# Router logits accumulated in two column tiles of one PSUM bank, then merged while being turned to token rows

A Trainium2 kernel in Tile, reviewed for correctness before it was run.

## The reference

~~~python
import math
import jax, jax.numpy as jnp
from jax import lax
import numpy as np
D_MODEL = 2048
BATCH = 1
SEQ = 256
DEPTH = 1
MIX_WIDTH = D_MODEL
ATTN_WIDTH = MIX_WIDTH // 2
POOL_WIDTH = MIX_WIDTH - ATTN_WIDTH
N_DIFF_HEADS = 8
DIFF_HEAD_DIM = ATTN_WIDTH // N_DIFF_HEADS // 2
DIFF_V_DIM = 2 * DIFF_HEAD_DIM
POOL_WINDOWS = (2, 4, 8, 16)
N_POOL_GROUPS = len(POOL_WINDOWS)
POOL_GROUP_DIM = POOL_WIDTH // N_POOL_GROUPS
IN_WIDTH = 3 * ATTN_WIDTH + POOL_WIDTH
N_EXPERT_GROUPS = 4
EXPERTS_PER_GROUP = 8
N_EXPERTS = N_EXPERT_GROUPS * EXPERTS_PER_GROUP
TOP_K_FINE = 2
D_FF_EXPERT = D_MODEL // 4
Q_BLOCK = 128
RMS_EPS = 1e-6
NEG_INF = -1e30
kernel_name = "hymba_diffattn_pool_hmoe_block"
def rmsnorm(x, g):
    xf = x.astype(jnp.float32)
    y = xf * lax.rsqrt(jnp.mean(xf * xf, axis=-1, keepdims=True) + RMS_EPS)
    return (y * g.astype(jnp.float32)).astype(x.dtype)
def alibi_slopes(n_heads):
    return jnp.exp2(-8.0 * jnp.arange(1, n_heads + 1, dtype=jnp.float32) / n_heads)
def diff_attention(q, k, v, lam, subln_g, lam_init):
    B, S = q.shape[0], q.shape[1]
    nb = S // Q_BLOCK
    q1 = q[:, :, :, 0].transpose(0, 2, 1, 3)
    q2 = q[:, :, :, 1].transpose(0, 2, 1, 3)
    k1 = k[:, :, :, 0].transpose(0, 2, 1, 3)
    k2 = k[:, :, :, 1].transpose(0, 2, 1, 3)
    vh = v.transpose(0, 2, 1, 3)
    scale = DIFF_HEAD_DIM ** -0.5
    slopes = alibi_slopes(N_DIFF_HEADS)
    key_pos = jnp.arange(S, dtype=jnp.int32)
    def to_blocks(t):
        return t.reshape(B, N_DIFF_HEADS, nb, Q_BLOCK, -1).transpose(2, 0, 1, 3, 4)
    def block(args):
        q1i, q2i, bi = args
        qpos = bi * Q_BLOCK + jnp.arange(Q_BLOCK, dtype=jnp.int32)
        dist = qpos[:, None] - key_pos[None, :]
        bias = jnp.where(dist[None] >= 0,
                         -slopes[:, None, None] * dist[None].astype(jnp.float32),
                         NEG_INF)
        s1 = jnp.einsum('bhqd,bhkd->bhqk', q1i, k1).astype(jnp.float32) * scale + bias
        s2 = jnp.einsum('bhqd,bhkd->bhqk', q2i, k2).astype(jnp.float32) * scale + bias
        a = jax.nn.softmax(s1, axis=-1) - lam * jax.nn.softmax(s2, axis=-1)
        return jnp.einsum('bhqk,bhkv->bhqv', a.astype(vh.dtype), vh)
    out = lax.map(block, (to_blocks(q1), to_blocks(q2), jnp.arange(nb, dtype=jnp.int32)))
    out = out.transpose(1, 2, 0, 3, 4).reshape(B, N_DIFF_HEADS, S, DIFF_V_DIM)
    out = rmsnorm(out, subln_g) * (1.0 - lam_init)
    return out.transpose(0, 2, 1, 3).reshape(B, S, ATTN_WIDTH)
def pool_mixer(u, pool_w, pool_scale):
    B, S = u.shape[0], u.shape[1]
    ug = u.reshape(B, S, N_POOL_GROUPS, POOL_GROUP_DIM)
    pos = jnp.arange(S, dtype=jnp.int32)
    outs = []
    for gi, w in enumerate(POOL_WINDOWS):
        ch = ug[:, :, gi, :].astype(jnp.float32)
        csum = jnp.pad(jnp.cumsum(ch, axis=1), ((0, 0), (1, 0), (0, 0)))
        lag = jnp.pad(csum, ((0, 0), (w - 1, 0), (0, 0)))[:, :S]
        count = jnp.minimum(pos + 1, w).astype(jnp.float32)
        mean = (csum[:, 1:] - lag) / count[None, :, None]
        outs.append(mean - ch)
    pooled = jnp.stack(outs, axis=2).astype(u.dtype)
    mixed = jnp.einsum('bsgc,gce->bsge', pooled, pool_w)
    return mixed.reshape(B, S, POOL_WIDTH) * pool_scale
def hierarchical_moe(xn, w_coarse, b_coarse, w_fine, b_fine, w_gate, w_up, w_down):
    B, S, D = xn.shape
    T = B * S
    xt = xn.reshape(T, D)
    tok = jnp.arange(T, dtype=jnp.int32)
    coarse = jnp.einsum('td,dg->tg', xt, w_coarse).astype(jnp.float32) + b_coarse.astype(jnp.float32)
    gsel = jnp.argmax(coarse, axis=-1)
    p_group = jax.nn.softmax(coarse, axis=-1)[tok, gsel]
    fine = jnp.einsum('td,gde->tge', xt, w_fine).astype(jnp.float32) + b_fine.astype(jnp.float32)[None]
    fine_sel = fine[tok, gsel]
    top_v, top_i = lax.top_k(fine_sel, TOP_K_FINE)
    wts = jax.nn.softmax(top_v, axis=-1) * p_group[:, None]
    eidx = gsel[:, None] * EXPERTS_PER_GROUP + top_i
    combine = jnp.sum(jax.nn.one_hot(eidx, N_EXPERTS, dtype=jnp.float32) * wts[..., None], axis=1)
    combine = combine.astype(xn.dtype)
    y = jnp.zeros((T, D), dtype=xn.dtype)
    for g in range(N_EXPERT_GROUPS):
        sl = slice(g * EXPERTS_PER_GROUP, (g + 1) * EXPERTS_PER_GROUP)
        hg = jnp.einsum('td,edf->tef', xt, w_gate[sl])
        hu = jnp.einsum('td,edf->tef', xt, w_up[sl])
        h = jax.nn.silu(hg) * hu * combine[:, sl, None]
        y = y + jnp.einsum('tef,efd->td', h, w_down[sl])
    return y.reshape(B, S, D)
def setup_inputs(seed: int = 0) -> dict:
    key = jax.random.key(seed)
    ks = jax.random.split(key, 20)
    f32 = jnp.float32
    L, D = DEPTH, D_MODEL
    def nrm(k, shape, scale):
        return jax.random.normal(k, shape, f32) * scale
    return {
        "x": jax.random.normal(ks[0], (BATCH, SEQ, D), f32),
        "norm1_g": 1.0 + nrm(ks[1], (L, D), 0.02),
        "w_in": nrm(ks[2], (L, D, IN_WIDTH), D ** -0.5),
        "lambda_q1": nrm(ks[3], (L, DIFF_HEAD_DIM), 0.1),
        "lambda_k1": nrm(ks[4], (L, DIFF_HEAD_DIM), 0.1),
        "lambda_q2": nrm(ks[5], (L, DIFF_HEAD_DIM), 0.1),
        "lambda_k2": nrm(ks[6], (L, DIFF_HEAD_DIM), 0.1),
        "subln_g": 1.0 + nrm(ks[7], (L, DIFF_V_DIM), 0.02),
        "pool_w": nrm(ks[8], (L, N_POOL_GROUPS, POOL_GROUP_DIM, POOL_GROUP_DIM), POOL_GROUP_DIM ** -0.5),
        "pool_scale": 1.0 + nrm(ks[9], (L, POOL_WIDTH), 0.1),
        "w_out": nrm(ks[10], (L, MIX_WIDTH, D), MIX_WIDTH ** -0.5),
        "norm2_g": 1.0 + nrm(ks[11], (L, D), 0.02),
        "w_coarse": nrm(ks[12], (L, D, N_EXPERT_GROUPS), D ** -0.5),
        "b_coarse": nrm(ks[13], (L, N_EXPERT_GROUPS), 0.01),
        "w_fine": nrm(ks[14], (L, N_EXPERT_GROUPS, D, EXPERTS_PER_GROUP), D ** -0.5),
        "b_fine": nrm(ks[15], (L, N_EXPERT_GROUPS, EXPERTS_PER_GROUP), 0.01),
        "w_gate": nrm(ks[16], (L, N_EXPERTS, D, D_FF_EXPERT), D ** -0.5),
        "w_up": nrm(ks[17], (L, N_EXPERTS, D, D_FF_EXPERT), D ** -0.5),
        "w_down": nrm(ks[18], (L, N_EXPERTS, D_FF_EXPERT, D), D_FF_EXPERT ** -0.5),
        "final_norm_g": 1.0 + nrm(ks[19], (D,), 0.02),
    }
def reference(x, norm1_g, w_in, lambda_q1, lambda_k1, lambda_q2, lambda_k2, subln_g,
              pool_w, pool_scale, w_out, norm2_g, w_coarse, b_coarse, w_fine, b_fine,
              w_gate, w_up, w_down, final_norm_g):
    B, S, D = x.shape
    h = x
    for l in range(DEPTH):
        lam_init = 0.8 - 0.6 * math.exp(-0.3 * l)
        xn = rmsnorm(h, norm1_g[l])
        proj = jnp.einsum('bsd,de->bse', xn, w_in[l])
        q = proj[..., :ATTN_WIDTH].reshape(B, S, N_DIFF_HEADS, 2, DIFF_HEAD_DIM)
        k = proj[..., ATTN_WIDTH:2 * ATTN_WIDTH].reshape(B, S, N_DIFF_HEADS, 2, DIFF_HEAD_DIM)
        v = proj[..., 2 * ATTN_WIDTH:3 * ATTN_WIDTH].reshape(B, S, N_DIFF_HEADS, DIFF_V_DIM)
        u = proj[..., 3 * ATTN_WIDTH:]
        lam = (jnp.exp(jnp.sum(lambda_q1[l].astype(jnp.float32) * lambda_k1[l].astype(jnp.float32)))
               - jnp.exp(jnp.sum(lambda_q2[l].astype(jnp.float32) * lambda_k2[l].astype(jnp.float32)))
               + lam_init)
        attn_out = diff_attention(q, k, v, lam, subln_g[l], lam_init)
        pool_out = pool_mixer(u, pool_w[l], pool_scale[l])
        mixed = jnp.concatenate([attn_out, pool_out], axis=-1)
        h = h + jnp.einsum('bsm,md->bsd', mixed, w_out[l])
        hn = rmsnorm(h, norm2_g[l])
        h = h + hierarchical_moe(hn, w_coarse[l], b_coarse[l], w_fine[l], b_fine[l],
                                 w_gate[l], w_up[l], w_down[l])
    return rmsnorm(h, final_norm_g)
_drawn_inputs = setup_inputs
def setup_inputs(seed=0):
    import zlib
    import numpy as np
    out = dict(_drawn_inputs(seed))
    spreads = {}
    factors = {'lambda_q2': 54.732,
     'subln_g': 3.14,
     'b_coarse': 30.129,
     'b_fine': 13.991,
     'final_norm_g': 8.466,
     'norm2_g': 3.24}
    for name, (base, spread) in spreads.items():
        noise = np.random.default_rng([zlib.crc32(name.encode()), seed]).standard_normal(out[name].shape)
        drawn = base * np.exp(spread * noise) if base else spread * noise
        out[name] = __import__('jax').numpy.asarray(drawn.astype(out[name].dtype))
    for name, factor in factors.items():
        out[name] = (out[name] * factor).astype(out[name].dtype)
    return out
~~~

## The kernel before

This version passed the check below.

Parts that the change does not touch are left out, as marked.

~~~python
import math
from contextlib import ExitStack
import concourse.bass as bass
import concourse.tile as tile
from concourse import mybir
from concourse.masks import make_identity
from concourse._compat import with_exitstack
F32 = mybir.dt.float32
F32R = mybir.dt.float32r
BF16 = mybir.dt.bfloat16
I32 = mybir.dt.int32
AF = mybir.ActivationFunctionType
OP = mybir.AluOpType
AX = mybir.AxisListType
P = 128
T = 2
S = 256
D = 2048
KT = D // P
NCK = 512
NH = 8
HD = 64
VD = 128
NG = 4
EG = 8
NE = NG * EG
FF = 512
NR = NG + NE
C = 32
EB = P // C
EPS = 1e-6
GU_ORDER = ([(h, m) for h in range(2) for m in range(2)], [(h, m) for m in range(2) for h in range(2)])
WINDOWS = (2, 4, 8, 16)
LAM_INIT = 0.8 - 0.6 * math.exp(-0.3 * 0)
N1, N2, N3 = 4, 3, 1
UN = 4096
AHEAD = 3
@with_exitstack
def hybrid_block(ctx: ExitStack, tc: tile.TileContext, x, xT, par, lam4d, rbias, w_in, pool_w, w_out, w_out_b,
                 w_gate, w_up, w_down, out):
    nc = tc.nc
    SB = lambda name, side, bufs=1: tc.tile_pool(name=name, bufs=bufs, side=side, reuse_waits="tile")
# ... lines 43 to 48 left out
    def PS(name):
        return psum.enter_context(tc.tile_pool(name=name, bufs=4, space=bass.MemoryType.PSUM, reuse_waits="tile"))
# ... lines 51 to 53 left out
    def bank(name):
        return psB.tile([P, 512], F32, tag="b", name=name)
    def wunit(name):
        return wpool.tile([P, UN], F32, tag="w", name=name, bufs=N1)
    pv = const.tile([P, 4 * KT + KT * NR + 9], F32, name="par")
    nc.scalar.dma_start(pv[:, 0:KT], par[:, 0:KT])
    g1, g2, g2c, gfc = (pv[:, i * KT:(i + 1) * KT] for i in range(4))
    wr = pv[:, 4 * KT:4 * KT + KT * NR].rearrange("p (k c) -> p k c", k=KT)
    psc = pv[:, 4 * KT + KT * NR:4 * KT + KT * NR + 8]
    sg = pv[:, 4 * KT + KT * NR + 8:4 * KT + KT * NR + 9]
    xv = x[0].rearrange("(t p) d -> t p d", p=P)
    views = [w_in[c] for c in (4, 5, 0, 2, 1, 3, 6, 7)] + [w_out[c] for c in range(3)] + [w_out_b[c] for c in range(2)]
# ... lines 66 to 81 left out
    for j in range(4):
        xr = front.tile([P, 4, S], F32, tag="t4", name=f"xraw{j}", bufs=4)
# ... lines 84 to 96 left out
    for t in range(T):
        nc.sync.dma_start(xt[t], xv[t])
    nc.sync.dma_start(pv[:, KT:], par[:, KT:])
    lam4 = front.tile([P, 4, HD], F32, name="lam4")
    nc.sync.dma_start(lam4, lam4d[None].to_broadcast([P, 4, HD]))
    rb = const.tile([P, NR], F32, name="rb")
    nc.sync.dma_start(rb, rbias.to_broadcast([P, NR]))
    ones_b = const.tile([P, P], BF16, name="ones_b")
    nc.vector.memset(ones_b, 1.0)
    zero_b = front.tile([P, NCK], BF16, tag="k1", name="zero_b")
# ... lines 107 to 112 left out
    nc.scalar.activation(const.tile([P, 1], F32, tag="root", name="exp0", bufs=2), ones_b[:, 0:1], AF.Exp)
    ident = const.tile([P, P], F32, name="ident")
    make_identity(nc, ident)
    ip = front.tile([P, 3 * P], I32, name="ip")
    negd = front.tile([P, 3 * P], F32, name="negd")
    nc.gpsimd.iota(ip[:, 0:P], pattern=[[1, P]], base=0, channel_multiplier=-1)
    nc.gpsimd.iota(ip[:, P:3 * P], pattern=[[1, 2 * P]], base=-P, channel_multiplier=-1)
    nc.vector.tensor_copy(negd, ip)
    for s in (slice(0, P), slice(2 * P, 3 * P)):
        nc.gpsimd.affine_select(out=negd[:, s], in_=negd[:, s], compare_op=OP.is_ge, fill=-1e33,
                                base=0, pattern=[[-1, P]], channel_multiplier=1)
    ones = const.tile([P, P], F32, name="ones")
    nc.vector.memset(ones, 1.0)
    tri_b = const.tile([P, P], BF16, name="tri_b")
    nc.vector.tensor_scalar(tri_b, ip[:, 0:P], 0.0, None, op0=OP.is_ge)
    iota_s = const.tile([P, EB, C], F32, name="iota_s")
    nc.gpsimd.iota(iota_s, pattern=[[0, EB], [1, C]], base=1, channel_multiplier=0,
                   allow_small_or_imprecise_dtypes=True)
    low = const.tile([P, EG, EG], F32, name="low")
# ... lines 132 to 134 left out
    iota_m = const.tile([P, NG], F32, name="iota_m")
    nc.gpsimd.iota(iota_m, pattern=[[1, NG]], base=-NG, channel_multiplier=0,
                   allow_small_or_imprecise_dtypes=True)
    sel = const.tile([P, C], F32, name="sel")
    nc.vector.tensor_add(sel, ident[:, 0:C], ident[:, C:2 * C])
    nc.vector.tensor_add(sel, sel, ident[:, 2 * C:3 * C])
    nc.vector.tensor_add(sel, sel, ident[:, 3 * C:4 * C])
    def rsqrt(pool, dst, ssq, n, tag):
        shp = list(ssq.shape)
        a = pool.tile(shp, F32, tag=tag + "a", name=tag + "a")
        nc.vector.tensor_scalar(a, ssq, 1.0 / n, EPS, op0=OP.mult, op1=OP.add)
        h = pool.tile(shp, I32, tag=tag + "h", name=tag + "h")
        nc.vector.tensor_scalar(h, a.bitcast(I32), 1, None, op0=OP.logical_shift_right)
        nc.vector.tensor_scalar(dst.bitcast(I32), h, -1.0, float(0x5F3759DF), op0=OP.mult, op1=OP.add)
        q = pool.tile(shp, F32, tag=tag + "q", name=tag + "q")
# ... lines 150 to 153 left out
    def rsqrt_of(dst, a, tag):
        q = const.tile(list(a.shape), F32, tag=tag + "q", name=tag + "q", bufs=2)
# ... lines 156 to 161 left out
    def load_root(after):
        nc.scalar.activation(const.tile([P, 1], F32, tag="root", name="root", bufs=2), after, AF.Sqrt, scale=0.0)
    xhi = [front.tile([P, 8, S], F32R, name=f"xhi{i}") for i in range(2)]
    xlo = [front.tile([P, 8, S], F32R, name=f"xlo{i}") for i in range(2)]
# ... lines 166 to 170 left out
    mhi = [mpool.tile([P, 8, S], F32R, tag="m", name=f"mhi{i}", bufs=4) for i in range(2)]
    mlo = [mpool.tile([P, 8, S], F32R, tag="m", name=f"mlo{i}", bufs=4) for i in range(2)]
# ... lines 173 to 176 left out
    def split(s_):
# ... lines 178 to 182 left out
        hi, lo = (stage.tile([P, NCK], F32R, tag=n, name=f"{n}{s_}", bufs=AHEAD + 1)
                  .rearrange("p (k n) -> p k n", k=k) for n in ("whi", "wlo"))
        w = u[:, i * k:i * k + k, :]
        nc.scalar.copy(hi, w)
        nc.vector.tensor_sub(lo, w, hi.bitcast(F32))
        parts[s_] = hi, lo
    def multiply(s_):
        c, jj, i = steps[s_]
        whi, wlo = parts.pop(s_)
        ks, n = whi.shape[1:]
        first, last = s_ == start[c], s_ == start[c + 1] - 1
        if first:
            accs[c] = [psA.tile([P, NCK], F32, tag="acc", name=f"acc{c}_{t}")[:, 0:n] for t in range(2)]
        for kk in range(ks):
            k = (4 * orders[c][jj] + i) * ks + kk
            st, sp = first and kk == 0, last and kk == ks - 1
            ahi, alo = ((v[k // 8][:, k % 8, :] for v in (xhi, xlo)) if c < 8 else
                        (v[k // 8][:, k % 8, :] for v in (mhi, mlo)))
            if c < 2 or c >= 8:
                for t in range(T):
                    tp = slice(t * P, (t + 1) * P)
                    nc.tensor.matmul(accs[c][t], ahi[:, tp], whi[:, kk, :], start=st, stop=False)
                    nc.tensor.matmul(accs[c][t], ahi[:, tp], wlo[:, kk, :], start=False, stop=False)
                    nc.tensor.matmul(accs[c][t], alo[:, tp], whi[:, kk, :], start=False, stop=sp)
            else:
                for ct in range(4):
                    o = accs[c][ct // 2][:, ct % 2 * S:ct % 2 * S + S]
                    wh, wl = whi[:, kk, ct * P:(ct + 1) * P], wlo[:, kk, ct * P:(ct + 1) * P]
                    for l, r, b, e in ((wh, ahi, st and ct % 2 == 0, False), (wh, alo, False, False),
                                       (wl, ahi, False, sp)):
                        nc.tensor.matmul(o, l, r, start=b, stop=e, skip_group_check=True)
# ... lines 214 to 219 left out
    ssq1 = const.tile([P, T], F32, tag="ss", name="ssq1")
    ssq1p = const.tile([P, T, 4], F32, tag="ssq", name="ssq1p")
    rstd1 = const.tile([P, T], F32, tag="rstd", name="rstd1")
    rrow = front.tile([P, S], F32, name="rrow")
    rrow2 = rrow[:, None, :].to_broadcast([P, 2, S])
    nlam = const.tile([P, 1], F32, name="nlam")
    inv = front.tile([P, 16], F32, name="inv")
    def x_squares(t):
        for n in range(4):
            cs = slice(n * NCK, (n + 1) * NCK)
            nc.scalar.activation(xt[t][:, cs], xt[t][:, cs], AF.Square, accum_out=ssq1p[:, t, n:n + 1])
    at(24)(lambda: x_squares(0))
    at(26)(lambda: x_squares(1))
    @at(28)
    def _():
        nc.vector.tensor_reduce(ssq1, ssq1p, axis=AX.X, op=OP.add)
        rsqrt(const, rstd1, ssq1, D, "n")
        dg = front.tile([P, T, P], F32, tag="k1", name="dg")
        for t in range(T):
            nc.vector.tensor_scalar(dg[:, t, :], ident, rstd1[:, t:t + 1], None, op0=OP.mult)
        evac_v(0)
        @at(32)
# ... lines 242 to 245 left out
    vt = front.tile([P, T, 8 * VD], F32, name="vt")
# ... lines 247 to 252 left out
    def _():
        lj, ls = lam4[:, 0::2, :], const.tile([P, 2], F32, name="ls")
# ... lines 255 to 259 left out
        nc.vector.tensor_scalar(sg, sg, 1.0 - LAM_INIT, None, op0=OP.mult)
        nc.vector.tensor_tensor(wr, wr, g2c[:, :, None].to_broadcast([P, KT, NR]), op=OP.mult)
        nc.gpsimd.iota(inv, pattern=[[1, 16]], base=1, channel_multiplier=0, allow_small_or_imprecise_dtypes=True)
        nc.vector.reciprocal(inv, inv)
    rng = (slice(0, P), slice(P, 3 * P))
    qk, heads, sums = {}, {}, {}
    def evac_qk(c, i):
        d = qk[c, i] = front.tile([P, 4, S], F32, tag="t4", name=f"{'qk'[i]}{c}", bufs=4)
# ... lines 268 to 274 left out
    def scores(h):
        c = h // 4
        if h % 4 == 0:
            heads[c] = front.tile([P, 4, T, VD], F32, tag="t4", name=f"o{c}", bufs=4)
            sums[c] = front.tile([P, 4, T], F32, tag="ss", name=f"ss{c}", bufs=2)
        q, k = (qk[c, i][:, h % 4, :] for i in range(2))
        s = front.tile([P, 2, 3 * P], F32, tag="s", name=f"s{h}", bufs=2)
        sc = [bank(f"sc{h}_{c}") for c in range(2)]
        for ts, ss, ks in ((slice(0, P), slice(0, P), slice(0, P)), (slice(P, 3 * P), slice(P, S), slice(0, S))):
            for c in range(2):
                r = slice(c * HD, (c + 1) * HD)
                nc.tensor.matmul(sc[c][:, ts], q[r, ss], k[r, ks], start=True, stop=True)
        for c in range(2):
            nc.vector.scalar_tensor_tensor(s[:, c, :], negd, 2.0 ** (-8.0 * (h + 1) / NH),
                                           sc[c][:, 0:3 * P], op0=OP.mult, op1=OP.add)
        nm = front.tile([P, 2, 2], F32, tag="nm", name=f"nm{h}", bufs=2)
        sm = front.tile([P, 2, 2], F32, tag="sm", name=f"sm{h}", bufs=2)
# ... lines 292 to 304 left out
    def turn(h):
        s = qk.pop(("s", h))
        pa = bank(f"pa{h}")
        for i in range(3):
            nc.tensor.transpose(pa[:, i * P:(i + 1) * P], s[:, 0, i * P:(i + 1) * P], ident)
        aT = qk["a", h] = front.tile([P, 3 * P], F32, tag="aT", name=f"aT{h}", bufs=2)
        nc.scalar.copy(aT, pa[:, 0:3 * P])
    def values(h):
        aT, o, ss = qk.pop(("a", h)), heads[h // 4][:, h % 4], sums[h // 4][:, h % 4, :]
        po = bank(f"po{h}").rearrange("p (t n) -> p t n", t=4)
        hc = slice(h * VD, (h + 1) * VD)
        nc.tensor.matmul(po[:, 0, :], aT[:, 0:P], vt[:, 0, hc], start=True, stop=True)
        nc.tensor.matmul(po[:, 1, :], aT[:, P:2 * P], vt[:, 0, hc], start=True, stop=False)
        nc.tensor.matmul(po[:, 1, :], aT[:, 2 * P:3 * P], vt[:, 1, hc], start=False, stop=True)
        nc.vector.tensor_copy(o, po[:, 0:T, :])
        sq = front.tile([P, VD], F32, tag="sq", name=f"sq{h}", bufs=2)
# ... lines 321 to 327 left out
    def sub_norm(c):
        rs = front.tile([P, 4, T], F32, tag="rs", name=f"rs{c}", bufs=2)
        rsqrt(front, rs, sums[c], VD, "sub")
        nc.vector.tensor_tensor(heads[c], heads[c], rs[:, :, :, None].to_broadcast([P, 4, T, VD]), op=OP.mult)
    def heads_out(c):
        for i in range(4):
            pm = bank(f"pm{c}{i}")
            for t in range(T):
                nc.tensor.transpose(pm[:, t * P:(t + 1) * P], heads[c][:, i, t, :], ident)
            put_mixed(4 * c + i, pm[:, 0:S], sg)
    for c in range(2):
# ... lines 339 to 349 left out
    def windows(gi):
        w, acc = WINDOWS[gi], accs[6 + gi // 2][gi % 2]
        ug = front.tile([P, 2, 16 + S], F32, tag="ug", name=f"ug{gi}", bufs=2)
# ... lines 353 to 355 left out
        while n < w:
            lo = 16 - (w - 2 * n)
            nxt = front.tile([P, 2, 16 + S], F32, tag="win", name=f"win{gi}_{n}", bufs=2)
            nc.vector.tensor_add(nxt[:, :, lo:], cur[:, :, lo:], cur[:, :, lo - n:16 + S - n])
            cur, n = nxt, 2 * n
        pd = pools[gi] = front.tile([P, 2, S], F32, tag="pd", name=f"pd{gi}", bufs=2)
        nc.vector.scalar_tensor_tensor(pd[:, :, w:], cur[:, :, 16 + w:], 1.0 / w, ug[:, :, 16 + w:],
                                       op0=OP.mult, op1=OP.subtract)
        nc.vector.tensor_mul(pd[:, :, 0:w], cur[:, :, 16:16 + w], inv[:, None, 0:w].to_broadcast([P, 2, w]))
        nc.vector.tensor_sub(pd[:, :, 0:w], pd[:, :, 0:w], ug[:, :, 16:16 + w])
    def pool_out(gi):
        pd = pools.pop(gi)
        pp = bank(f"pp{gi}").rearrange("p (e s) -> p e s", e=2)
        for et in range(2):
            for ct in range(2):
                nc.tensor.matmul(pp[:, et, :], pw[:, gi, ct, et * P:(et + 1) * P], pd[:, ct, :],
                                 start=(ct == 0), stop=(ct == 1))
        for et in range(2):
            put_mixed(NH + 2 * gi + et, pp[:, et, :], psc[:, 2 * gi + et:2 * gi + et + 1])
    @at(start[6])
    def _():
        nonlocal pw
        pw = wunit("pw")[:, 0:2048].rearrange("p (g c e) -> p g c e", g=4, c=2)
        nc.sync.dma_start(pw, pool_w)
    pw = None
    for gi in range(4):
        at(start[7 + gi // 2] + 2 * (gi % 2))(lambda gi=gi: windows(gi))
        at(start[7 + gi // 2] + 6 + 2 * (gi % 2))(lambda gi=gi: pool_out(gi))
    ht, lgp, xb = [], [], {}
    back = None
    cols = [(n * NCK, NCK) for n in range(3)] + [(3 * NCK + n * NCK // 2, NCK // 2) for n in range(2)]
    ssq2 = const.tile([P, T, 5], F32, name="ssq2")
    def load_x(n):
        c0, cn = cols[n]
        for t in range(T):
            xb[n, t] = back.tile([P, NCK], F32, tag="eo" + "hl"[t], name=f"xb{n}{t}", bufs=1)[:, 0:cn]
            nc.gpsimd.dma_start(xb[n, t], xv[t][:, c0:c0 + cn])
    def by_rows(t, n):
        c0, cn = cols[n]
        return ht[t].rearrange("s k p -> s p k")[:, c0 // KT:(c0 + cn) // KT, :]
    def keep_h(n):
        for t in range(T):
            nc.scalar.copy(by_rows(t, n), xb[n, t].rearrange("s (p k) -> s p k", k=KT))
    def residual(n):
        if n == 0:
            lgp.append(bank("lgp"))
        for t in range(T):
            h, acc = xb[n, t], accs[8 + n][t]
            nc.vector.tensor_add(h, h, acc)
            if t and n == 4:
                nc.vector.scalar_tensor_tensor(acc, h, 1.0, h, op0=OP.mult, op1=OP.mult,
                                               accum_out=ssq2[:, t, n:n + 1])
            else:
                nc.scalar.activation(acc, h, AF.Square, accum_out=ssq2[:, t, n:n + 1])
    ss2 = const.tile([P, T], F32, name="ss2")
    @at(start[12] + 4)
    def _():
        nc.vector.tensor_reduce(ss2, ssq2[:, :, 0:4], axis=AX.X, op=OP.add)
        nc.vector.tensor_scalar(ss2, ss2, 1.0 / D, EPS, op0=OP.mult, op1=OP.add)
        load_root(ss2[:, 0:1])
    hTs = {}
    def turn_h(n):
        half = cols[n][1] // P // 2
        for i in range(2):
            pt = bank(f"hTp{n}{i}").rearrange("p (k t s) -> p k t s", k=2, t=T)[:, 0:half]
            for t in range(T):
                for kk in range(half):
                    c0 = (half * i + kk) * P
                    nc.tensor.transpose(pt[:, kk, t, :], xb[n, t][:, c0:c0 + P], ident)
            hT = hTs[n, i] = back.tile([P, 2, T, P], F32, tag=f"part{i}", name=f"hT{n}{i}", bufs=1)[:, 0:half]
            (nc.scalar.copy if i else nc.vector.tensor_copy)(hT, pt)
    def logits(n):
        c0, cn = cols[n]
        half = cn // P // 2
        for i in range(2):
            hT = hTs.pop((n, i))
            for kk in range(half):
                k = c0 // P + half * i + kk
                nc.tensor.matmul(lgp[0][0:NR, 0:S], wr[:, k, :], hT[:, kk].rearrange("p t s -> p (t s)"),
                                 start=(k == 0), stop=(k == KT - 1))
    for n in range(4):
        at(start[9 + n])(lambda n=n: residual(n))
        at(start[9 + n] + 2)(lambda n=n: turn_h(n))
        at(start[9 + n] + 3)(lambda n=n: keep_h(n))
        at(start[9 + n] + 4)(lambda n=n: (logits(n), load_x(n + 1)))
    for s_ in range(AHEAD):
        split_x(s_)
        split(s_)
    for s_ in range(len(steps)):
        if s_ + AHEAD < KT:
            split_x(s_ + AHEAD)
        if s_ + AHEAD < len(steps):
            split(s_ + AHEAD)
        if s_ == start[8] + 12:
            right.close()
            back = right.enter_context(SB("back", "right"))
            for t in range(T):
                ht.append(back.tile([P, KT, P], F32, name=f"h{t}"))
            load_x(0)
        for f in along[s_]:
            f()
        multiply(s_)
    residual(4)
    turn_h(4)
    logits(4)
    nc.vector.scalar_tensor_tensor(ss2, ssq2[:, :, 4], 1.0 / D, ss2, op0=OP.mult, op1=OP.add)
    rstd2 = const.tile([P, T], F32, name="rstd2")
    root2 = rsqrt_of(rstd2, ss2, "n2")
    hot = back.tile([P, NCK // 2], BF16, tag="hot", name="hot", bufs=1)
    nc.scalar.copy(hot, xb[4, 0])
    keep_warm(hot, 8, "warm1")
    lgT = back.tile([P, T, P], F32, tag="bk", name="lgT", bufs=2)[0:NR]
    pl = bank("pl").rearrange("p (t c) -> p t c", t=T)
    turned = nc.scalar.copy(lgT.rearrange("p t s -> p (t s)"), lgp[0][0:NR, 0:S])
    for t in range(T):
        plt = nc.tensor.transpose(pl[:, t, 0:NR], lgT[:, t, :], ident[0:NR, 0:NR])
    with tc.issue_after(plt.ins):
        keep_warm(hot, 34, "warm11")
    lg = const.tile([P, T, NR], F32, name="lg")
    for t in range(T):
        nc.vector.scalar_tensor_tensor(lg[:, t, :], pl[:, t, 0:NR], rstd2[:, t:t + 1], rb,
                                       op0=OP.mult, op1=OP.add)
    with tc.issue_after(turned.ins):
        keep_h(4)
    left.close()
    psum.close()
    stage2 = left.enter_context(SB("stage2", "left"))
    psA, psB = PS("psA2"), PS("psB2")
    def small(name, *shape):
        return const.tile([P, *shape], F32, name=name)
    coarse = lg[:, :, 0:NG]
    fine = lg[:, :, NG:].rearrange("p t (g e) -> p t g e", g=NG)
    ohg, cm, cat = small("ohg", T, NG), small("cm", T), small("cat", T)
    nc.vector.tensor_reduce(cm, coarse, axis=AX.X, op=OP.max)
    for t in range(T):
        nc.vector.scalar_tensor_tensor(ohg[:, t, :], coarse[:, t, :], cm[:, t:t + 1], iota_m,
                                       op0=OP.is_equal, op1=OP.mult)
    nc.vector.tensor_reduce(cat, ohg, axis=AX.X, op=OP.min)
    nc.vector.tensor_tensor(ohg, iota_m[:, None, :].to_broadcast([P, T, NG]),
                            cat[:, :, None].to_broadcast([P, T, NG]), op=OP.is_equal)
    fp, fs = small("fp", T, NG, EG), small("fs", T, EG)
    nc.vector.tensor_mul(fp, fine, ohg[:, :, :, None].to_broadcast([P, T, NG, EG]))
    nc.vector.tensor_reduce(fs, fp.rearrange("p t g e -> p t e g"), axis=AX.X, op=OP.add)
    gt, eq = small("gt", T, EG, EG), small("eq", T, EG, EG)
    rank, sel8 = small("rank", T, EG), small("sel8", T, EG)
    other = fs[:, :, None, :].to_broadcast([P, T, EG, EG])
    own = fs[:, :, :, None].to_broadcast([P, T, EG, EG])
    nc.vector.tensor_tensor(eq, other, own, op=OP.is_equal)
    nc.vector.tensor_tensor(gt, other, own, op=OP.is_gt)
    nc.vector.tensor_mul(eq, eq, low[:, None].to_broadcast([P, T, EG, EG]))
    nc.vector.tensor_add(gt, gt, eq)
    nc.vector.tensor_reduce(rank, gt, axis=AX.X, op=OP.add)
    msk = const.tile([P, T, NG, EG], BF16, name="msk")
    ohg_b = ohg[:, :, :, None].to_broadcast([P, T, NG, EG])
    nc.vector.tensor_scalar(sel8, rank, 2.0, None, op0=OP.is_lt)
    nc.vector.tensor_tensor(msk, ohg_b, sel8[:, :, None, :].to_broadcast([P, T, NG, EG]), op=OP.mult)
    mskf = msk.rearrange("p t g e -> p t (g e)")
    pos = bank("pos")
    nc.tensor.matmul(pos[:, 0:NE], tri_b, mskf[:, 0, :], start=True, stop=True)
    nc.tensor.matmul(pos[:, NE:2 * NE], ones_b, mskf[:, 0, :], start=True, stop=False)
    nc.tensor.matmul(pos[:, NE:2 * NE], tri_b, mskf[:, 1, :], start=False, stop=True)
    slot = small("slot", T, NE)
    nc.vector.tensor_tensor(slot, pos[:, 0:2 * NE].rearrange("p (t e) -> p t e", t=T), mskf, op=OP.mult)
    gate_v = w_gate[0].rearrange("e (p k) f -> e p k f", k=KT)
    up_v = w_up[0].rearrange("e (p k) f -> e p k f", k=KT)
    down_v = w_down[0].rearrange("e (p k) n -> e p k n", k=4)
    ring = ["b"] * N2 + ["w"] * N1 + ["s"] * N3
    nth = [0]
    def unit(name):
        r = ring[nth[0] % len(ring)]
        nth[0] += 1
        pool, bufs = {"b": (back, N2), "w": (wpool, N1), "s": (stage2, N3)}[r]
        return pool.tile([P, UN], F32, tag=r, name=name, bufs=bufs)
    def single(name, own):
        return back.tile([P, D], F32, tag="b1", name=name, bufs=1) if own else \
            mpool.tile([P, D], F32, tag="m", name=name, bufs=4)
    def load_expert(e):
        gu, ds = ([], []), []
        for h, m in GU_ORDER[e == NE - 1]:
            if (e, h, m) == (0, 0, 0):
                for k in range(0, 8, 4):
                    gu[0].append(single(f"wg0_{k}", k == 0).rearrange("p (k f) -> p k f", k=4))
                    nc.sync.dma_start(gu[0][-1], gate_v[0, :, k:k + 4, :])
                continue
            u = unit(f"w{'gu'[m]}{e}_{h}").rearrange("p (k f) -> p k f", k=8)
            src = (gate_v, up_v)[m][e, :, 8 * h:8 * h + 8, :]
# ... lines 542 to 545 left out
        if e < 2:
            for f in range(2):
                ds.append(single(f"wd{e}_{f}", e and f == 0))
                nc.sync.dma_start(ds[-1], down_v[e, :, f, :])
        if e < NE - 1:
# ... lines 551 to 561 left out
    def gather(b):
        oh = back.tile([P, T, EB, C], F32, tag="oh", name=f"oh{b}", bufs=2)
# ... lines 564 to 566 left out
        xe = mpool.tile([P, KT, P], F32, tag="m", name=f"xe{b}", bufs=4)
        def step(k4):
            pg_ = bank(f"pg{b}_{k4}")
            for kk in range(4):
                for t in range(T):
                    nc.tensor.matmul(pg_[:, kk * P:(kk + 1) * P], ht[t][:, 4 * k4 + kk, :],
                                     oh[:, t].rearrange("p e s -> p (e s)"), start=(t == 0), stop=(t == T - 1))
            nc.vector.tensor_tensor(xe[:, 4 * k4:4 * k4 + 4, :], pg_.rearrange("p (k s) -> p k s", k=4),
                                    g2[:, 4 * k4:4 * k4 + 4, None].to_broadcast([P, 4, P]), op=OP.mult)
        return xe, step, last_oh
    def expert_in(e, xe, gu, rs, step=None):
        i = e % EB
        acc = [psA.tile([P, 512], F32, tag="acc", name=f"gu{e}{m}") for m in range(2)]
        for h, m in GU_ORDER[e == NE - 1]:
            for j in (2 * h, 2 * h + 1):
                if step and m == 0:
                    step(j)
                for kk in range(4):
                    nc.tensor.matmul(acc[m][C * kk:C * (kk + 1), :], xe[:, 4 * j + kk, i * C:(i + 1) * C],
                                     gu[m][j][:, kk, :], start=(j == 0), stop=(j == 3))
        hT = bank(f"hT{e}").rearrange("p (m f s) -> p m f s", m=4, f=4)
        for m in range(2):
            part = back.tile([P, FF], F32, tag=f"part{m}", name=f"part{m}_{e}", bufs=1)
            o, a = part.rearrange("s (k p) -> s k p", k=4), acc[m].rearrange("s (p k) -> s k p", k=4)
            if e == NE - 1 and m:
                keep_warm(gu[m][3][:, 3, 0:P], 3, "warm21", ones)
            if m == 0 or e == NE - 1:
# ... lines 594 to 596 left out
            for f in range(4):
                nc.tensor.matmul(hT[:, m, f, :], part[:, f * P:(f + 1) * P], sel, start=True, stop=True)
        if e == NE - 1:
            keep_warm(part[:, 0:P], 3, "warm22", ones)
        hs = back.tile([P, 4, C], F32, tag="hs", name=f"hs{e}", bufs=2)
        nc.scalar.activation(hs, hT[:, 0], AF.Silu)
        nc.vector.tensor_mul(hs, hs, hT[:, 1])
        return hs
    def way_back(e):
        pb = bank(f"pb{e}")
        last = e == NE - 1
        rep = back.tile([P, T, P], F32, tag="rep", name=f"rep{e}", bufs=1)
        for t in range(T):
            nc.vector.tensor_scalar(rep[:, t], iota_s.rearrange("p a s -> p (a s)"), slot[:, t, e:e + 1],
                                    None, op0=OP.is_equal)
            if not last:
                nc.tensor.transpose(pb[:, t * P:(t + 1) * P], rep[:, t], ident)
        for t in range(T):
            nc.tensor.matmul(pb[:, S:S + 2], rep[:, t], cwr[:, t, e:NE + 1:NE - e], start=(t == 0), stop=(t == T - 1))
        ws_ = back.tile([P, 2], F32, tag="ws", name=f"ws{e}", bufs=2)
# ... lines 617 to 622 left out
        bk = back.tile([P, T, P], F32R, tag="bk", name=f"bk{e}", bufs=2)
        nc.vector.tensor_copy(bk, pb[:, 0:S].rearrange("p (t s) -> p t s", t=T))
        nc.vector.tensor_copy(ws_, pb[:, S:S + 2])
        return bk, ws_[:, 0:1], ws_[:, 1:2]
    def products(e, hs, ds):
        pd = bank(f"pd{e}")
        for f in range(4):
            for n in range(4):
                nc.tensor.matmul(pd[C * n:C * (n + 1), :], hs[:, f, :], ds[f][:, n * NCK:(n + 1) * NCK],
                                 start=(f == 0), stop=(f == 3))
            if e == NE - 1 and f < 3:
                keep_warm(ds[f][:, 0:P], 4, f"warm3{f}", ones)
        return pd
    def expert_out(e, hs, ds, bk, ws_):
        pd = products(e, hs, ds)
        eo = hi, lo = [back.tile([P, NCK], F32R, tag="eo" + v, name=f"eo{v}{e}", bufs=1) for v in "hl"]
        nc.scalar.activation(hi, pd, AF.Copy, scale=ws_)
        nc.vector.scalar_tensor_tensor(lo, pd, ws_, hi.bitcast(F32), op0=OP.mult, op1=OP.subtract)
        for t in range(T):
            for n in range(4):
                ps = bank(f"py{e}_{t}{n}")
                rows = slice(C * n, C * (n + 1))
                for i in range(2):
                    nc.tensor.matmul(ps, bk[rows, t, :], eo[i][rows, :], start=(i == 0), stop=(i == 1))
                cs = slice(n * NCK, (n + 1) * NCK)
                if e:
                    nc.vector.tensor_add(y[t][:, cs], y[t][:, cs], ps)
                else:
                    v = [a.rearrange("s (p k) -> s p k", k=KT) for a in (y[t][:, cs], ps)]
                    nc.vector.tensor_add(v[0], ht[t].rearrange("s k p -> s p k")[:, 32 * n:32 * n + 32, :], v[1])
    def overflow(hnT, wts):
        kcnt = const.tile([P, 1], F32, name="kcnt")
        cwo = const.tile([P, T, NE], F32, name="cwo")
        iota_e = const.tile([P, NE], F32, name="iota_e")
        pick = const.tile([P, NE], F32, name="pick")
        ccol = const.tile([P, 1], F32, name="ccol")
# ... lines 659 to 662 left out
        for t in range(T):
            dgr = back.tile([P, T, P], F32, tag="rep", name=f"dgr{t}", bufs=1)[:, 0]
            nc.vector.tensor_scalar(dgr, ident, rstd2[:, t:t + 1], None, op0=OP.mult)
            for k4 in range(4):
                pt = bank(f"hnp{t}{k4}")
                for kk in range(4):
                    nc.tensor.matmul(pt[:, kk * P:(kk + 1) * P], ht[t][:, 4 * k4 + kk, :], dgr,
                                     start=True, stop=True)
                nc.vector.tensor_tensor(hnT[:, 4 * k4:4 * k4 + 4, :], pt.rearrange("p (k s) -> p k s", k=4),
                                        g2[:, 4 * k4:4 * k4 + 4, None].to_broadcast([P, 4, P]), op=OP.mult)
            nc.vector.memset(kcnt, 0.0)
            with tc.For_i(0, NE, 1) as e:
                acc = [psA.tile([P, 512], F32, tag="acc", name=f"og{t}{m}") for m in range(2)]
                for m, v in enumerate((gate_v, up_v)):
                    for k in range(KT):
                        wt = wts[:, 2 * m + k % 2, :]
                        nc.gpsimd.dma_start(wt, v[bass.ds(e, 1), :, k, :].rearrange("o p f -> (o p) f"))
                        for f in range(4):
                            nc.tensor.matmul(acc[m][:, f * P:(f + 1) * P], wt[:, f::4], hnT[:, k, :],
                                             start=(k == 0 and f == 0), stop=(k == KT - 1), skip_group_check=True)
                hs = back.tile([P, FF], F32, tag="eoh", name=f"ohs{t}", bufs=1)
                nc.scalar.activation(hs, acc[0], AF.Silu)
# ... lines 685 to 689 left out
                for n in range(4):
                    cs = slice(n * NCK, (n + 1) * NCK)
                    po = bank(f"opo{t}{n}")
                    for f in range(4):
# ... lines 694 to 700 left out
    y = [mpool.tile([P, D], F32, tag="m", name=f"y{t}", bufs=4) for t in range(T)]
    def weigh():
# ... lines 703 to 722 left out
        most_i = const.tile([P, 1], I32, name="most_i")
# ... lines 724 to 732 left out
    tok4 = const.tile([P, T], F32, name="tok4")
    nc.gpsimd.iota(tok4, pattern=[[4 * P, T]], base=4, channel_multiplier=4, allow_small_or_imprecise_dtypes=True)
    place = const.tile([P, 1], F32, name="place")
    quarter = const.tile([P, 1], F32, name="quarter")
    for n in range(4):
        nc.vector.memset(quarter[C * n:C * (n + 1), :], n - 4.0)
    def all_rows(gf, junk):
        ssq3 = const.tile([P, T, 4], F32, tag="ssq", name="ssq3")
        ss3 = const.tile([P, T], F32, tag="ss", name="ss3")
        rstd3 = const.tile([P, T], F32, tag="rstd", name="rstd3")
        for t in range(T):
            for n in range(4):
                ys, acc = y[t][:, n * NCK:(n + 1) * NCK], ssq3[:, t, n:n + 1]
                if t and n < 2:
                    nc.vector.scalar_tensor_tensor(junk[0], ys, 1.0, ys, op0=OP.mult, op1=OP.mult, accum_out=acc)
                else:
# ... lines 749 to 751 left out
        for t in range(T):
            for n in range(4):
                cs = slice(n * NCK, (n + 1) * NCK)
                nc.vector.scalar_tensor_tensor(y[t][:, cs], y[t][:, cs], rstd3[:, t:t + 1], gf[:, cs],
                                               op0=OP.mult, op1=OP.mult)
            nc.sync.dma_start(out[0].rearrange("(t p) d -> t p d", p=P)[t], y[t])
    for e in range(NE):
        if 1 < e + 1 < NE:
            ws[e + 1] = ws.get(e + 1) or load_expert(e + 1)
        if e and e % EB == 0:
            xe, step, _ = gather(e // EB)
            for j in range(4):
                step(j)
        gu, ds = ws.pop(e)
        if e == NE - 1:
            break
        bk, ws_, rs = way_back(e) if e else bk0
        hs = expert_in(e, xe, gu, rs) if e else hs0
        expert_out(e, hs, ds, bk, ws_)
        if e == NE // 2 - 2:
            n_most = nc.values_load(most_i[0:1, 0:1], min_val=0, max_val=S)
            hnT = mpool.tile([P, KT, P], F32, tag="m", name="hnT", bufs=4)
            wts = back.tile([P, 4, FF], F32, tag="b1", name="wts", bufs=1)
            with tc.If(n_most > C):
                overflow(hnT, wts)
        if e == NE - 4:
            gf = mpool.tile([P, D], F32, tag="m", name="gf", bufs=4)
            for n in range(4):
                dgf = back.tile([P, 4, P], F32, tag="part1", name=f"dgf{n}", bufs=1)
                for kk in range(4):
                    nc.vector.tensor_scalar(dgf[:, kk, :], ident, gfc[:, 4 * n + kk:4 * n + kk + 1], None, op0=OP.mult)
                pgf = bank(f"pgf{n}")
                nc.tensor.matmul(pgf, ones, dgf.rearrange("p k s -> p (k s)"), start=True, stop=True)
                nc.scalar.copy(gf[:, n * NCK:(n + 1) * NCK], pgf)
    rows, ws_, rs = way_back(e)
    own = back.tile([P, 4, NCK], F32, tag="b1", name="own", bufs=1)
    yr, gr, z, sq = (own[:, i, :] for i in range(4))
    pr = bank("pr")
    for t in range(T):
        for n in range(4):
            nc.tensor.matmul(pr[C * n:C * (n + 1), :], rows[:, t, C * n:C * (n + 1)], y[t][:, n * NCK:(n + 1) * NCK],
                             start=(t == 0), stop=(t == T - 1))
    nc.scalar.copy(yr, pr)
    for n in range(4):
        nc.scalar.copy(gr[C * n:C * (n + 1), :], gf[C * n:C * (n + 1), n * NCK:(n + 1) * NCK])
    same = back.tile([P, EB, C], F32, tag="oh", name="same", bufs=2)
    for n in range(4):
        nc.vector.tensor_copy(same[:, n, :], sel)
    index = const.tile([P, 1], mybir.dt.uint32, name="index")
    empty = const.tile([P, 1], F32, name="empty")
# ... lines 802 to 808 left out
    ssr = const.tile([P, 2], F32, name="ssr")
    for i in range(2):
        cs = slice(i * NCK // 2, (i + 1) * NCK // 2)
        nc.vector.scalar_tensor_tensor(z[:, cs], pd[:, cs], ws_, yr[:, cs], op0=OP.mult, op1=OP.add)
        nc.scalar.activation(sq[:, cs], z[:, cs], AF.Square, accum_out=ssr[:, i:i + 1])
# ... lines 814 to 816 left out
    ms = const.tile([P, 1], F32, name="ms")
    rr = const.tile([P, 1], F32, name="rr")
# ... lines 819 to 824 left out
_OUTS = [((1, 256, 2048), 'float32')]
def _layout(i):
    import numpy as np
    a = {k: np.asarray(v) for k, v in i.items()}
    rows = lambda v: v.reshape(P, KT)
    tiles = lambda v: v.reshape(-1, P).T
    router = np.concatenate([a["w_coarse"][0], a["w_fine"][0].transpose(1, 0, 2).reshape(D, NE)], axis=1)
    par = np.concatenate([
        rows(a["norm1_g"][0]), rows(a["norm2_g"][0]), tiles(a["norm2_g"][0]), tiles(a["final_norm_g"]),
        router.reshape(KT, P, NR).transpose(1, 0, 2).reshape(P, KT * NR),
        tiles(a["pool_scale"][0]), a["subln_g"][0][:, None]], axis=1)
    w_out = a["w_out"][0].reshape(KT, P, D)
    return {
        "x": a["x"],
        "xT": a["x"][0].T.reshape(P, KT, S),
        "par": par,
        "lam4": np.concatenate([a["lambda_q1"], a["lambda_k1"], a["lambda_q2"], a["lambda_k2"]]),
        "rbias": np.concatenate([a["b_coarse"], a["b_fine"][0].reshape(1, NE)], axis=1),
        "w_in": a["w_in"][0].reshape(P, KT, 8, NCK).transpose(2, 0, 1, 3),
        "pool_w": a["pool_w"][0].reshape(4, 2, P, 256).transpose(2, 0, 1, 3),
        "w_out": w_out[:, :, :3 * NCK].reshape(KT, P, 3, NCK).transpose(2, 1, 0, 3),
        "w_out_b": w_out[:, :, 3 * NCK:].reshape(KT, P, 2, NCK // 2).transpose(2, 1, 0, 3),
        "w_gate": a["w_gate"], "w_up": a["w_up"], "w_down": a["w_down"],
    }
def kernel(**inputs):
# ... lines 850 to 856 left out
    for name, a in _layout(inputs).items():
        a = _np.ascontiguousarray(a)
        arrays[f"in_{name}_dram"] = a
        args.append(nc.dram_tensor(f"in_{name}_dram", a.shape, _mybir.dt.from_np(a.dtype), kind="ExternalInput").ap())
    for i, (shape, dtype) in enumerate(_OUTS):
        dt = _mybir.dt.from_np(_np.dtype(dtype))
        args.append(nc.dram_tensor(f"out_{i}_dram", shape, dt, kind="ExternalOutput").ap())
# ... lines 864 to 869 left out
~~~

## The change

The router product uses only 36 output columns, so most of the TensorE array is idle during each of its 16 contraction steps. The change runs two halves of the contraction side by side. One half accumulates into partitions 0–35 of the `lgp` bank and the other into partitions 64–99, so that neighbouring matmuls use different column tiles. VectorE and ScalarE each copy one half to `lgT`. The former transposes become pairs of identity matmuls that accumulate in PSUM, which both turns the logits and adds the two halves.

~~~diff
--- before.py
+++ after.py
@@ -426,14 +426,14 @@
             (nc.scalar.copy if i else nc.vector.tensor_copy)(hT, pt)
     def logits(n):
         c0, cn = cols[n]
         half = cn // P // 2
-        for i in range(2):
-            hT = hTs.pop((n, i))
-            for kk in range(half):
-                k = c0 // P + half * i + kk
-                nc.tensor.matmul(lgp[0][0:NR, 0:S], wr[:, k, :], hT[:, kk].rearrange("p t s -> p (t s)"),
-                                 start=(k == 0), stop=(k == KT - 1))
+        hT = [hTs.pop((n, i)) for i in range(2)]
+        for kk in range(half):
+            for i in range(2):
+                nc.tensor.matmul(lgp[0][64 * i:64 * i + NR, 0:S], wr[:, c0 // P + half * i + kk, :],
+                                 hT[i][:, kk].rearrange("p t s -> p (t s)"),
+                                 start=(n == 0 and kk == 0), stop=(n == 4))
     for n in range(4):
         at(start[9 + n])(lambda n=n: residual(n))
         at(start[9 + n] + 2)(lambda n=n: turn_h(n))
         at(start[9 + n] + 3)(lambda n=n: keep_h(n))
@@ -463,13 +463,18 @@
     root2 = rsqrt_of(rstd2, ss2, "n2")
     hot = back.tile([P, NCK // 2], BF16, tag="hot", name="hot", bufs=1)
     nc.scalar.copy(hot, xb[4, 0])
     keep_warm(hot, 8, "warm1")
-    lgT = back.tile([P, T, P], F32, tag="bk", name="lgT", bufs=2)[0:NR]
+    lgT = back.tile([P, T, P], F32, tag="bk", name="lgT", bufs=2)
     pl = bank("pl").rearrange("p (t c) -> p t c", t=T)
-    turned = nc.scalar.copy(lgT.rearrange("p t s -> p (t s)"), lgp[0][0:NR, 0:S])
+    for i in range(2):
+        rows = slice(64 * i, 64 * i + NR)
+        turned = (nc.vector.tensor_copy, nc.scalar.copy)[i](
+            lgT[rows].rearrange("p t s -> p (t s)"), lgp[0][rows, 0:S])
     for t in range(T):
-        plt = nc.tensor.transpose(pl[:, t, 0:NR], lgT[:, t, :], ident[0:NR, 0:NR])
+        for i in range(2):
+            rows = slice(64 * i, 64 * i + NR)
+            plt = nc.tensor.matmul(pl[:, t, 0:NR], lgT[rows, t, :], ident[rows, rows], start=(i == 0), stop=(i == 1))
     with tc.issue_after(plt.ins):
         keep_warm(hot, 34, "warm11")
     lg = const.tile([P, T, NR], F32, name="lg")
     for t in range(T):
~~~

## The check

The check is the build for the chip, then a run in the instruction-level simulator with its race detector on. The run must end, and the outputs must be finite and agree with the reference within bounds. The ways it can end:

A. it passes
B. a data race: two accesses to the same memory (SBUF, PSUM or DRAM) that nothing orders, a PSUM bank conflict among them
C. a semaphore race: a wait that different increments can meet, or an increment or clear that is not ordered with a wait and can change what the wait sees
D. deadlock or hang: instructions wait on each other for ever, whether the build finds the cycle, the simulator stops, or the run times out
E. NaN or inf turns up in an output or on the way
F. wrong values: finite, but they differ from the reference by more than the check allows
G. a read of memory that was never written or still holds another tile's data, or an access out of bounds
H. the build refuses the kernel: no space, an operand or instruction that the hardware rules do not allow, or a check of the builder such as low-precision accumulation
I. the chip stops the program with an error

## The review, before the run

**Row tiles meeting in `pl` (least trusted).** The pair `nc.tensor.matmul(pl[:, t, 0:NR], lgT[rows, t, :], ident[rows, rows], start=(i == 0), stop=(i == 1))` contracts over partitions 0–35 and then 64–99. These are two row tiles writing the same 36 columns of one bank in all four quadrants, back to back.

The Trainium skill ("PSUM — Partial Sum Buffer") says that simultaneous writes from different row tiles to one bank and quadrant collide on silicon, and leaves their synchronisation to software. Other visible row-tiled code avoids this: `scores` gives each half its own `sc[c]`, and `expert_out` gives each `n` its own `ps`.

Here program order on PE and Tile's serialising of same-bank accesses are the only protection. In a simulator that runs PE in order, the second matmul simply adds to the first. A detector that treated row tiles as concurrent would report a conflict.

**Accumulation flags of `lgp`.** `cols` gives `half` = 2, 2, 2, 1, 1, so each half gets 2+2+2+1+1 = 8 matmuls. The index `c0 // P + half * i + kk` covers 0–3, 4–7, 8–11, 12–13 and 14–15, each once. `start` is true once per half (n=0, kk=0). `stop` is true once per half, because `half` is 1 at n=4.

Partitions 0–35 occupy quadrants 0 and 1; partitions 64–99 occupy quadrants 2 and 3. The second start therefore cannot clear the first half's bits. `expert_in` already keeps four partition-disjoint groups open in one bank without `skip_group_check`.

**Accumulation flags of `pl`.** The `i` loop is inside the `t` loop, so the t=0 group closes before the t=1 start clears the bank's bits. That start leaves t=0's data intact. If t=1, i=0 were hoisted above t=0, i=1, the latter would overwrite its partial sum. Same-bank serialisation keeps them in order.

**Tile legality.** 36 columns fit a 64-wide column tile, legal at 0 and 64. 36 contraction rows fit a 64-high row tile at 0 and 64; both operands start at the same partition. F32 row tiling at 64 appears in `scores`, and F32 column tiling appears in `expert_in`. The copies of 36 partitions from partition 64 stay within the upper half.

**DVE and ACT reading `lgp`.** The two copies touch quadrants 0–1 and 2–3. They write disjoint rows of `lgT`. Tile orders both after the last accumulating matmuls and before the identity matmuls that read their rows.

**Unwritten bytes.** `lgT` rows 36–63 and 100–127 are never written, and neither matmul reads them. The same rows of `lgp` are not copied. The final `pl[:, t, 0:NR]` is fully written.

**Identity blocks.** `ident[64:100, 64:100]` is a 36×36 identity, so the second matmul adds row 64+j of `lgT` into column j. The sum is the whole logit.

**Slots.** `lgT` still takes one slot of tag `bk` with the same shape. `lgp` and `pl` are the same two banks. `part0` and `part1` are both popped before the interleaved matmuls, whose inputs `turn_h` has already produced. No new cycle of waits appears.

**Ordering hooks.** `turned` ends as the ScalarE copy (i=1), the engine on which `keep_h(4)` issues. `plt` ends as the last PE matmul, so `keep_warm` is queued behind it.

**Names.** The outer `rows` is reassigned before its later use from `way_back`; `expert_out` has its own local `rows`.

**Numerics.** Two eight-step sums plus one addition replace a sixteen-step sum, all in F32. An expert choice could flip only on a near tie at rounding level, which is unlikely over 256 tokens.

Chances: A 73%, B 13%, C 1%, D 2%, E 1%, F 4%, G 1%, H 4%, I 1%.
Forecast: A.

## The result

The version failed with a data race.

~~~text
PsumBankConflict: PSUM bank conflict (core 0): PE WRITE(pl_3554) and the earlier PE WRITE(pl_3554) both use PSUM bank 7, partitions 0-31, and nothing orders them: the earlier instruction is PE instruction #2022 and engine PE is only synchronized with PE instructions through #2013. PSUM collision: two Tensor Engine matmuls from different row tiles (stationary operands at SBUF partitions 0 and 64, tiling mode 64x128) write the same PSUM bank quadrant (partitions 0-127 and 0-127) without ordering. The PE array runs different row tiles of one tiling mode concurrently; on trn2 this is NRT error 1004 (PSUM_COLLISION) at 4 or more fp32 columns per matmul and silently wrong sums at 1-2 columns. Order the two with a semaphore wait, or put them on different banks. (neuron-cc's scheduler fences such pairs, in a pass concourse does not run; Tile serializes the accesses to each PSUM bank.)
Prior Instruction I-3557 :  PE Matmult wait:S[DVE_49]>=446 out=[dt.float32@pl_3554_set:[[512, 128], [1, 36]]] in=[dt.float32@ident_131_set:[[128, 36], [1, 36]], dt.float32@lgT_3553_set:[[256, 36], [1, 128]]] start_tensor_calc=True stop_tensor_calc=False tile_size=(64, 128) tile_position=(0, 0) 
Current Instruction I-3558 :  PE Matmult wait:S[Activation_49]>=316 out=[dt.float32@pl_3554_set:[[512, 128], [1, 36]]] in=[dt.float32@ident_131_set+8256:[[128, 36], [1, 36]], dt.float32@lgT_3553_set+16384:[[256, 36], [1, 128]]] start_tensor_calc=False stop_tensor_calc=True tile_size=(64, 128) tile_position=(64, 0) 
~~~

## The repair

A later version passed the same check. Against the failing version:

~~~diff
--- before.py
+++ after.py
@@ -446,40 +446,41 @@
             split_x(s_ + AHEAD)
         if s_ + AHEAD < len(steps):
             split(s_ + AHEAD)
         if s_ == start[8] + 12:
             right.close()
             back = right.enter_context(SB("back", "right"))
             for t in range(T):
                 ht.append(back.tile([P, KT, P], F32, name=f"h{t}"))
             load_x(0)
+            lgT = back.tile([P, T, P], F32, tag="bk", name="lgT", bufs=2)
+            nc.vector.memset(lgT, 0.0)
+            pick = back.tile([P, EB * C], F32, tag="hs", name="pick", bufs=2)[:, 0:NR]
+            nc.vector.tensor_add(pick, ident[:, 0:NR], ident[:, 64:64 + NR])
         for f in along[s_]:
             f()
         multiply(s_)
     residual(4)
     turn_h(4)
     logits(4)
     nc.vector.scalar_tensor_tensor(ss2, ssq2[:, :, 4], 1.0 / D, ss2, op0=OP.mult, op1=OP.add)
     rstd2 = const.tile([P, T], F32, name="rstd2")
     root2 = rsqrt_of(rstd2, ss2, "n2")
     hot = back.tile([P, NCK // 2], BF16, tag="hot", name="hot", bufs=1)
     nc.scalar.copy(hot, xb[4, 0])
     keep_warm(hot, 8, "warm1")
-    lgT = back.tile([P, T, P], F32, tag="bk", name="lgT", bufs=2)
     pl = bank("pl").rearrange("p (t c) -> p t c", t=T)
     for i in range(2):
         rows = slice(64 * i, 64 * i + NR)
         turned = (nc.vector.tensor_copy, nc.scalar.copy)[i](
             lgT[rows].rearrange("p t s -> p (t s)"), lgp[0][rows, 0:S])
     for t in range(T):
-        for i in range(2):
-            rows = slice(64 * i, 64 * i + NR)
-            plt = nc.tensor.matmul(pl[:, t, 0:NR], lgT[rows, t, :], ident[rows, rows], start=(i == 0), stop=(i == 1))
+        plt = nc.tensor.matmul(pl[:, t, 0:NR], lgT[:, t, :], pick, start=True, stop=True)
     with tc.issue_after(plt.ins):
         keep_warm(hot, 34, "warm11")
     lg = const.tile([P, T, NR], F32, name="lg")
     for t in range(T):
         nc.vector.scalar_tensor_tensor(lg[:, t, :], pl[:, t, 0:NR], rstd2[:, t:t + 1], rb,
                                        op0=OP.mult, op1=OP.add)
     with tc.issue_after(turned.ins):
         keep_h(4)
     left.close()
~~~

## Which parts matter

Each of these was run through the same check:

- only the part of the repair at lines 455 to 455 (from `for f in along[s_]:`) of the failing version: failed with a data race, as before
- the repair without its part at lines 467 to 467 (from `lgT = back.tile([P, T, P], F32, tag="bk", name="lgT", bufs=2)`) of the failing version: read memory that it had not written, or went out of bounds ("RuntimeError: Attempt to read data for sbuf tensor lgT_3557 (id: 559) accessed memory that's potentially conflicting with /   - ip_136 (line 116, id: 22) /   - negd_137 (line 117, id: 23)")
- the repair without its part at lines 474 to 476 (from `for i in range(2):`) of the failing version: failed with a data race, as before

## Why

**The fault.** The change turned each transpose into two matmuls that add up in PSUM: `plt = nc.tensor.matmul(pl[:, t, 0:NR], lgT[rows, t, :], ident[rows, rows], start=(i == 0), stop=(i == 1))`. With `rows = slice(64 * i, 64 * i + NR)`, the operands start at partition 0 for i=0 and at partition 64 for i=1. The message gives both `tile_size=(64, 128)`, at `tile_position=(0, 0)` and `tile_position=(64, 0)`: two row tiles of one tiling mode. Both write the same 36 columns of `pl` on partitions 0–127 of bank 7.

The reported pair is the t=0 trip. Neither `pl` operand has an offset, where t=1 would add 256 elements. In the later instruction, `lgT` is at 16384 = 64 × 256 and `ident` at 8256 = 64 × 128 + 64, which is i=1 with t=0.

**Why nothing orders them.** The first matmul waits on `S[DVE_49]>=446` and the second on `S[Activation_49]>=316`. These fit the two copies that fill the halves of `lgT`, one on VectorE and one on ScalarE. Neither printed wait is on PE. The tool says PE is synchronised with its own instructions only through #2013, while the first matmul is #2022. Program order on PE does not count, because the array runs different row tiles concurrently.

The message also says that Tile serialises accesses to each bank, yet the printed second matmul carries no PE wait. The evidence does not settle why.

**What the repair does.** The replacement at lines 474–476 removes the fault: one matmul per t, `nc.tensor.matmul(pl[:, t, 0:NR], lgT[:, t, :], pick, start=True, stop=True)`. It contracts over all 128 partitions, so no second row tile writes the bank. `pick` is `ident[:, 0:NR]` plus `ident[:, 64:64 + NR]`, with a 1 at (j, j) and at (64+j, j). Column j thus receives `lgT` row j plus row 64+j, the same sum the pair was meant to form. This is a cure, because the concurrent accumulation is gone and not merely hidden.

**What the runs of parts decide.**
- The insertion at line 455 alone (early `lgT`, `memset`, `pick`) still raced, since the pair of matmuls remained.
- The repair without 474–476 raced as before.
- The repair without the removal of line 467 read memory it had not written. The later `lgT = back.tile(...)` rebinds the name to a fresh tile without the `memset`. The full-height matmul then reads rows 36–63 and 100–127, which no copy fills. The tool names `ip` and `negd` as earlier owners of those bytes.

So the insertion and the removed line do not touch the race; they make the single matmul legal. The zeros in `pick` are no substitute for initialising `lgT`.

**What stayed.** The repaired version keeps the two column tiles of `lgp` and the split VectorE/ScalarE copies, and passes, so those parts of the change are not at fault. That the new lines stand as early as `s_ == start[8] + 12` is not shown to matter for correctness. The message points to two other remedies: a semaphore wait between the two matmuls, or different banks. With different banks the halves still need an add, and a VectorE instruction may take at most one tensor input from PSUM. Neither remedy was run.

## On a chip

It can do harm on a chip: the Trainium skill ("PSUM — Partial Sum Buffer") records that two TensorE writes from different row tiles of one tiling mode into one bank and quadrant raise error 1004 at four or more fp32 columns, and these matmuls write 36. Whether this pair overlaps on a given run depends on when the two copies finish, which nothing shown measures.

## The review in hindsight

The review named the exact line as least trusted and stated the collision rule. It even said that a detector treating row tiles as concurrent would report a conflict. It still forecast A and gave B 13%.

The step that went wrong is "program order on PE and Tile's serialising of same-bank accesses are the only protection", followed by "In a simulator that runs PE in order, the second matmul simply adds to the first." Both protections were assumed. Program order protects nothing between row tiles of one tiling mode that write one bank and quadrant, which is the point of the rule the review had just cited, and no line was found that makes the second matmul wait for the first.

The code gave two signs. The halves of `lgT` come from different engines through `(nc.vector.tensor_copy, nc.scalar.copy)[i]`, so the input dependencies lead to VectorE and ScalarE and give no order between the two matmuls. And the review itself noted that `scores` and `expert_out` give each row tile its own bank, so the printed parts of the passing code held no case of two row tiles accumulating into one. "Same-bank serialisation keeps them in order" repeats the unchecked assumption.

The judgements on the `lgp` column tiles and on the split copies hold: both survive in the passing version.

## What to carry to other kernels

When a contraction is split over partition ranges, check whether the pieces become different row tiles of the TensorE array. If they do, and the pieces share one tiling mode, they must not write one PSUM bank and quadrant without a real ordering; `start`/`stop` flags and program order on PE do not provide it. Different column tiles writing different quadrants of one bank did not raise this conflict in the passing version. A full-height matmul against a summing selection matrix avoided the clash here, but every partition it reads must have been written, including those the matrix multiplies by zero.
